# A change to a kernel

A Trainium2 kernel in raw Bass. Each change is traced through the code before it is run; then its result is given, and at the end why.

## The inputs

From the reference program:

~~~python
D_MODEL = 1024
BATCH = 1
SEQ = 256
DEPTH = 2
GRID_W = 64
CTX_LEN = 256
EPS = 1e-6
ROPE_BASE = 10000.0
ATTN_BLOCK = 128
A_HEADS = 4
A_DK = 128
A_DV = 128
A_WIDTH = A_HEADS * A_DK
HGRN_CHUNK = 16
B_HEADS = 4
B_HALF = 64
B_DV = 2 * B_HALF
B_WIDTH = B_HEADS * B_DV
EVEN_IN = 5 * A_WIDTH + 3 * B_WIDTH
C_HEADS = 16
C_KV_HEADS = 4
C_HEAD_DIM = 64
C_WINDOW = 128
ODD_IN = (C_HEADS + 2 * C_KV_HEADS) * C_HEAD_DIM
N_EXPERTS = 16
N_GROUPS = 4
EXPERTS_PER_GROUP = N_EXPERTS // N_GROUPS
TOP_K = 2
D_EXPERT = 1024
MOE_BLOCK = 128
N_EVEN = (DEPTH + 1) // 2
N_ODD = DEPTH // 2
F32 = jnp.float32
DEPTH_2 = 1
F_GROUP_W = 128
F_WIDTH = D_MODEL // 2
F_GROUPS = F_WIDTH // F_GROUP_W
D_INNER = (3 * D_MODEL) // 2
SSD_HEAD_DIM = 64
SSD_HEADS = D_INNER // SSD_HEAD_DIM
SSD_GROUPS = 4
D_STATE = 128
CONV_W = 3
CHUNK = 128
CONV_CH = D_INNER + 2 * SSD_GROUPS * D_STATE
N_BRANCH = 2
P_IN = F_WIDTH + D_INNER + CONV_CH + 2 * SSD_HEADS + N_BRANCH * D_MODEL
EC_FACTOR = 2
def setup_inputs(seed=0):
    out = dict(first_inputs(seed))
    for name, value in second_inputs(seed + 1).items():
        if name != "x":
            out[name + "_2"] = value
    return out
def setup_inputs(seed=0):
    import zlib
    import numpy as np
    out = dict(_drawn_inputs(seed))
    spreads = {}
    factors = {'hgrn_lb_logits': 3.872,
     'hgrn_onorm_g': 3.215,
     'swa_sink': 8.0,
     'norm_ffn_post_2': 4.029,
     'd_skip_2': 2.953}
    for name, (base, spread) in spreads.items():
        noise = np.random.default_rng([zlib.crc32(name.encode()), seed]).standard_normal(out[name].shape)
        drawn = base * np.exp(spread * noise) if base else spread * noise
        out[name] = __import__('jax').numpy.asarray(drawn.astype(out[name].dtype))
    for name, factor in factors.items():
        out[name] = (out[name] * factor).astype(out[name].dtype)
    return out
~~~

## The kernel

This version passes the check below. Parts that the changes do not touch are left out, as marked.

~~~python
import math
import numpy as np
import concourse.bass as bass
from concourse import mybir
P = 128
D = 1024
NS = 5
SLOT = 8 * 512
F32 = mybir.dt.float32
U32 = mybir.dt.uint32
I32 = mybir.dt.int32
F32R = mybir.dt.float32r
ALU = mybir.AluOpType
ACT = mybir.ActivationFunctionType
AX = mybir.AxisListType
EPS = 1e-6
BIG = 1e30
XROWS = 23 * P
C_ID, C_LE, C_LT, C_GE, C_COS, C_SIN, C_ROT, C_NF, C_NB = 0, 128, 256, 384, 512, 768, 1024, 1152, 1280
C_IOTA, C_ONE, C_EX, C_GW, C_REP, C_SUM = 1408, 1440, 1441, 1457, 1461, 1473
C_KEEP = 1489
# ... lines 22 to 58 left out
        for d, (even, odd) in enumerate(((near, t32), (t32, near))):
# ... lines 60 to 76 left out
        self.sem, self.base, self.step = sem, base, step
# ... lines 78 to 82 left out
    def new(self, name, by, step=1):
        idle = self.idle.setdefault(by, [])
        if idle:
            sem, base = idle.pop(0)
        else:
            self.made += 1
            sem, base = self.nc.alloc_semaphore(f"{name}_{self.made}"), 0
        sig = Sig(sem, base, step)
        sig.by = by
        return sig
# ... lines 93 to 97 left out
        self.eng, self.sem, self.n = eng, sem, 0
    def add(self, ins):
        ins.then_inc(self.sem, 1)
        self.n += 1
# ... lines 102 to 107 left out
class Pieces:
    def __init__(self):
        self.rows, self.at = [], {}
        self.slot, self.use, self.prev, self.order, self.count = [], [], [], [], {"pe": 0, "dve": 0}
    def add(self, key, src, by, k=8, width=512):
        self.at[key] = len(self.rows)
        self.rows.append((src, by, k, width))
        self.order.append(self.count[by])
        self.count[by] += 1
    def place(self, slots, start, end, extra=(), once=(), first=0):
        uses = {}
        for s in self.slot:
            uses[s] = uses.get(s, 0) + 1
        free = [(s, None) for s in slots]
        going = start
        for n in range(start, end):
            if n == first:
                free += [(s, None) for s in extra]
            if not free:
                while self.slot[going] in once:
                    going += 1
                free.append((self.slot[going], going))
                going += 1
            s, before = free.pop(0)
            self.slot.append(s)
            self.prev.append(before)
            self.use.append(uses.get(s, 0))
            uses[s] = uses.get(s, 0) + 1
def program(nc, I, out):
    pe, dve, act, pool, sp = nc.tensor, nc.vector, nc.scalar, nc.gpsimd, nc.sync
    S = Signals(nc)
    vs = Steps(dve, nc.alloc_semaphore("vector_step"))
# ... lines 140 to 152 left out
    def tile(name, words, at, dt=F32, parts=P):
# ... lines 154 to 161 left out
    X = fixed("X", 4 * D).rearrange("p (c d) -> p c d", c=4)
    MOD = fixed("MOD", D, parts=12)
    KC = fixed("KC", C_KEEP + 7)[:, 0:C_KEEP]
    ones = fixed("ones", P)
    CT = fixed("CT", 32)
    CP = fixed("CP", 672).rearrange("p (a c n) -> p a c n", a=2, c=8)
# ... lines 168 to 174 left out
    ident = KC[:, C_ID:C_ID + P]
    PS = nc.alloc_psum_tensor("PS", [P, 4096], F32)[:, :]
    def bank(i, n=1):
        return PS[:, i * 512:(i + n) * 512]
    def room(name, words, at, dt=F32, parts=P):
        assert at + words <= ROOM, (name, at + words)
        return tile(name, words, A0 + at, dt, parts)
# ... lines 182 to 192 left out
    def mm(o, l, r, start, stop, **kw):
        return pe.matmul(o, l, r, start=start, stop=stop, **kw)
    W = Pieces()
# ... lines 196 to 199 left out
    def add_ada(tag, w, js):
        for h in range(2):
            for j in js:
                W.add((tag, j, h), cols(w, 1024 * j + 512 * h), "pe")
    PAIRS = (("g", 0), ("g", 1), ("u", 0), ("u", 1), ("d", 0), ("d", 1))
    add_ada("ada0", ada[0], range(2))
    for n in range(4):
# ... lines 207 to 213 stand in the diff
        W.add(("wo", n), cols(wo, 512 * n), "dve")
    def add_half_rows(key, w):
        for h in range(2):
            W.add(key + (h,), cols(w, 0, k0=512 * h, k=4, width=D), "dve", k=4, width=D)
# ... lines 218 to 220 left out
                add_half_rows((0, e, m), moe[m][0, e])
        if e:
            add_half_rows((0, e - 1, "d"), moe["d"][0, e - 1])
# ... lines 224 to 231 stand in the diff
    end1 = len(W.rows)
    w2 = I["w_in_2"][0]
    W.add(("dt", 0), cols(w2, 4608, width=48), "pe", width=48)
# ... lines 235 to 248 left out
    moe2 = len(W.rows)
    last_experts = {"g": I["w_e_gate_2"], "u": I["w_e_up_2"], "d": I["w_e_down_2"]}
    for g in range(4):
        for m in "gud":
            for e0 in (4 * g, 4 * g + 2):
                for h in range(2):
                    for e in (e0, e0 + 1):
# ... lines 256 to 262 stand in the diff
    cut_high = S.new("cut_high", "act")
    cut_low = S.new("cut_low", "dve")
    unit_done = S.new("unit_done", "pe")
    wide_slots = {}
    def piece(key):
        n = W.at[key]
        s, (_, _, k, width) = W.slot[n], W.rows[n]
        a = ring_t[:, s * SLOT:(s + 1) * SLOT] if s < NS else wide_slots[s]
        return chunked(a[:, 0:k * width], k), n
    def piece_unit(key, q):
        n = W.at[key]
        s = W.slot[n]
        a = ring_t[:, s * SLOT:(s + 1) * SLOT] if s < NS else wide_slots[s]
# ... lines 276 to 292 left out
    def sync_pieces(start, end):
        for n in range(start, end):
            src, by, k, width = W.rows[n]
            before = W.prev[n]
            if before is not None and W.rows[before][1] == "pe":
                sp.wait_ge(*consumed(before))
            elif before is not None:
                sp.wait_ge(*cut_low(last_unit[before]))
            dst, _ = piece(next_key[n])
            sp.dma_start(dst, src).then_inc(landed(n)[0], 16)
    next_key = {n: key for key, n in W.at.items()}
    class Cut:
        def __init__(self, first, n, bufs, source=None, sigs=None):
# ... lines 306 to 314 left out
        def scalar(self, i):
# ... lines 316 to 319 left out
            if i >= len(self.bufs):
                act.wait_ge(*self.done(self.first + i - len(self.bufs)))
            act.copy(self.bufs[i % len(self.bufs)][0], w).then_inc(self.high.sem, 1)
        def vector(self, i):
            if i >= self.n:
                return
            w, _ = self.weights(i)
# ... lines 327 to 329 left out
        def tensor_T(self, i, outs, parts, q):
# ... lines 331 to 333 left out
            for j, o in enumerate(outs):
                sl = slice(j * P, (j + 1) * P)
# ... lines 336 to 361 left out
    def two(a):
        return a.rearrange("p (c t) -> p c t", c=2)
    def of_chunk(parts, c):
        return tuple((lambda k, a=a: a[:, k, c * P:(c + 1) * P]) for a in parts)
    def normed(chunks, shift, scale, U, HT, rs, squares, there=(), mod_there=()):
        n = len(chunks)
        groups = [r for r in range(2) if any(c // 2 == r for c in chunks)]
        nb = 4 * len(groups)
        MT = chunked(column(1880, 96), 8)
        squared, rooted, odd = S.new("squared", "act"), S.new("rooted", "act"), S.new("odd_turned", "act")
# ... lines 372 to 374 left out
        turned = S.new("turned", "pe")
# ... lines 376 to 381 left out
        class stage:
# ... lines 383 to 401 left out
            def vector_mean():
# ... lines 403 to 407 left out
                dve.tensor_scalar(rs[:, 0:n], rs[:, 0:n], 1.0 / D, EPS, ALU.mult, ALU.add).then_inc(meant.sem, 1)
# ... lines 409 to 411 left out
            def vector_rows():
# ... lines 413 to 415 left out
                for i in range(0, n, 2):
                    dve.tensor_scalar(U[:, chunks[i], :], X[:, chunks[i], :], rs[:, i:i + 1], None, ALU.mult).then_inc(even_made.sem, 1)
            def vector_out():
                dve.wait_ge(*mod_kept(0))
                for t in range(0, nb, 2):
                    dve.wait_ge(*turned(t))
# ... lines 422 to 435 left out
            def tensor_turn(banks):
                for t in banks:
# ... lines 438 to 448 left out
                    last.then_inc(turned.sem, 1)
# ... lines 450 to 452 left out
            ready = (even(nb // 2 - 1), odd(nb // 2 - 1))
# ... lines 454 to 456 left out
        S.retire(nb // 2, odd, even)
        S.retire(nb, turned)
# ... lines 459 to 463 left out
    def to_row(src):
        return src.rearrange("(a b) -> a b", a=1)
    def to_all(src, n):
# ... lines 467 to 473 stand in the diff
            ("ada0", 0, I["ada_b"][0], ((2, I["norm_mix_g"][0]), (8, I["norm_ffn_g"][0])), M0, range(2, 6)),
            ("ada1", 0, I["ada_b"][1], ((2, I["norm_mix_g"][1]), (8, I["norm_ffn_g"][1])), M1, range(6)),
            ("ada2", 1, I["b_mod_2"][0], ((2, I["norm_mix_pre_2"][0]), (4, I["norm_mix_post_2"][0]),
                                          (8, I["norm_ffn_pre_2"][0]), (10, I["norm_ffn_post_2"][0])), M2, range(6))):
# ... lines 478 to 527 stand in the diff
        sums, GB, _ = mod_tiles(u)
# ... lines 529 to 538 stand in the diff
        _, _, _, _, dst, js, h = MODS[u]
        _, GB, _ = mod_tiles(u)
        for _ in js:
            yield
        act.wait_ge(*mod_done(u))
        act.dma_start(dst[:, 512 * h:512 * h + 512], GB).then_inc(mod_out.sem, 16)
        yield
    def all_of(g):
        for _ in g:
            pass
    def in_turns(*parts):
        parts = list(parts)
        while parts:
            for g in list(parts):
                for _ in g:
                    break
# ... lines 555 to 561 stand in the diff
        for n, name in enumerate(("c", "c_ctx", "c_2", "c_ctx_2")):
            v = I[name] if name in ("c_ctx", "c_ctx_2") else I[name][0]
            sp.dma_start(c_rows[8 * n:8 * n + 8, :], v.rearrange("(a b) -> a b", b=P)).then_inc(c_in.sem, 16)
        sp.dma_start(KC, I["consts"][:, 0:C_KEEP]).then_inc(consts_in.sem, 16)
        sp.dma_start(X[:, 0:2, :], I["x"][0].rearrange("(c p) d -> p c d", p=P)).then_inc(x_in.sem, 16)
        sp.dma_start(X[:, 2:4, :], I["ctx"][0].rearrange("(c p) d -> p c d", p=P)).then_inc(x_in.sem, 16)
        sync_pieces(0, end0)
    def front_tensor():
        pe.wait_ge(*c_in(3))
        pe.wait_ge(*consts_in(0))
        pe.transpose(bank(7)[:, 0:32], c_rows, ident[0:32, 0:32]).then_inc(c_turned.sem, 1)
        normed0.tensor_turn(range(6))
        pe.wait_ge(*c_set(3))
        for u in range(2):
            all_of(mod_tensor(u))
# ... lines 577 to 582 left out
    def front_vector():
        dve.memset(ones, 1.0)
        dve.memset(CP, 0.0).then_inc(ones_set.sem, 1)
# ... lines 586 to 588 left out
        for half in range(2):
            for r in range(2):
                dve.tensor_copy(CP[:, half, :, 10 + r], CT[:, 16 * half + 8 * r:16 * half + 8 * r + 8]).then_inc(c_set.sem, 1)
# ... lines 592 to 610 left out
    part_tiles = [room("parts", 4096, 9984 + 4096 * i, F32R) for i in range(2)]
# ... lines 612 to 618 left out
    lbr, on, lg, lb, oml, t8 = small(128), small(128), small(24), small(8), small(8), small(8)
# ... lines 620 to 632 left out
    def part_scalar(HT, HP, q):
        sl = slice(2 * q, 2 * q + 2)
        act.copy(HP[0][:, sl, :], HT[:, sl, :]).then_inc(part_high.sem, 1)
    def part_vector(HT, HP, q):
        sl = slice(2 * q, 2 * q + 2)
# ... lines 638 to 744 left out
    def level_tiles(d, c):
        _, _, ee, kk, qq, _, _, _ = hgrn_tiles[d]
        return (ee, (FF, FB)[d][:, c, :, :].rearrange("p h t -> p (h t)")), (qq, kk)
    def hgrn_vector(d):
# ... lines 749 to 842 left out
    def hgrn_scalar(d):
# ... lines 844 to 858 left out
        for step, c in enumerate(chunk_order(d)):
            es, _ = level_tiles(d, c)
# ... lines 861 to 873 left out
                    ins.then_inc(R["exped"].sem, 1)
# ... lines 875 to 881 left out
            for i in range(4):
                sl = slice(32 * i, 32 * i + 32)
# ... lines 884 to 892 left out
            act.copy(tA, hgrn_bank(d, 10 * step + 8)).then_inc(R["t_taken"].sem, 1)
            yield
    def hgrn_tensor(d):
# ... lines 896 to 898 left out
        for step, c in enumerate(chunk_order(d)):
            Qf = Q[:, c, :, :].rearrange("p h t -> p (h t)")
            _, ws = level_tiles(d, c)
            yield
            for i in range(10):
                if 1 <= i < 9:
# ... lines 905 to 924 left out
                    else:
                        for h in range(4):
                            for j in range(4):
                                sl = slice(32 * j, 32 * j + 32)
                                last = mm(b[sl, 32 * h:32 * h + 32], h4(kl)[:, h, sl], h4(ql)[:, h, sl], True, True)
                    last.then_inc(R["scored"].sem, 1)
# ... lines 931 to 940 left out
            yield
# ... lines 942 to 945 left out
            for h in range(4):
                last = pe.transpose(b[:, h, :], h4(kk)[:, h, :], ident)
            last.then_inc(R["t_made"].sem, 1)
            yield
            b = h4(hgrn_bank(d, 10 * step + 9))
            pe.wait_ge(*R["t_taken"](step))
            for h in range(4):
# ... lines 953 to 971 stand in the diff
        R = recur[d]
        S.retire(4, R["forget"], R["key"], R["summed"], R["o_taken"], R["logged"], R["end_exp"], R["o_made"])
        S.retire(28, R["diff"], R["weighed"], R["exped"])
        S.retire(24, R["gathered"])
        S.retire(32, R["scored"])
# ... lines 977 to 982 left out
    ss = small(16)
    ht_in, mod_back = S.new("ht_in", "act_q", 16), S.new("mod_back", "pool_q", 16)
# ... lines 985 to 991 stand in the diff
        squares = hgrn_tiles[1]
        for c in allc:
            vs.add(dve.tensor_tensor(squares[c], O[:, c, :], O[:, c, :], ALU.mult))
        dve.wait_ge(*vs.now)
        for c in allc:
            vs.add(dve.tensor_reduce(ss[:, 4 * c:4 * c + 4], h4(squares[c]), AX.X, ALU.add))
# ... lines 998 to 1002 left out
        for c in allc:
            for h in range(4):
                sl = slice(h * P, (h + 1) * P)
                dve.scalar_tensor_tensor(out=G[:, c, sl], in0=O[:, c, sl], scalar=ss[:, 4 * c + h:4 * c + h + 1], in1=on,
# ... lines 1007 to 1013 stand in the diff
    onorm_gpsimd()
    act.wait_ge(*ht_in(0))
# ... lines 1016 to 1028 left out
    lam_in, sub_in, xp_zero = (S.new(n, "pool_q", 16) for n in ("lambda_in", "subln_in", "zeroed"))
# ... lines 1030 to 1035 left out
    NZ = XROWS // P
    def project_b_gpsimd():
# ... lines 1038 to 1042 left out
        for dst, n in [(XP, n) for n in range(NZ)] + [(YP, n) for n in range(16, NZ)]:
            pool.dma_start(dst[n * P:(n + 1) * P, :].rearrange("p (a b) -> p a b", a=4),
                           zeros.unsqueeze(1).to_broadcast([P, 4, 256])).then_inc(xp_zero.sem, 16)
    def project_b_scalar():
        for q in range(4):
            act.copy(HP2[0][:, 2 * q:2 * q + 2, :], HT[:, 2 * q:2 * q + 2, :]).then_inc(part_high.sem, 1)
# ... lines 1049 to 1051 left out
        for n in range(4):
            for q in range(4):
                cutB.scalar(4 * n + q + 2)
            if n == 0:
# ... lines 1056 to 1061 left out
                act.activation(l2, l2, ACT.Exp).then_inc(lam_exped.sem, 1)
# ... lines 1063 to 1106 left out
    def part_vector2(q):
        sl = slice(2 * q, 2 * q + 2)
        dve.wait_ge(*part_high(q))
        dve.tensor_tensor(HP2[1][:, sl, :], HT[:, sl, :], HP2[0][:, sl, :].bitcast(F32), ALU.subtract).then_inc(part_low.sem, 1)
    def project_b_tensor():
        def rope(src, i, b):
            pe.wait_ge(*raw(i))
            mm(b[:, 0:256], KC[:, C_ROT:C_ROT + P], src, True, True).then_inc(rope_made.sem, 1)
# ... lines 1115 to 1143 left out
    aT = [room("weights_T", 512, 16128 + 512 * i) for i in range(2)]
    small_top[0] = 392
    sts = [small(8) for _ in range(4)]
    ss = small(16)
    scored, maxed = S.new("scored", "pe"), S.new("maxed", "dve")
    exped, mixed = S.new("exped", "act"), S.new("mixed", "dve")
    turned, valued = S.new("turned", "pe"), S.new("valued", "pe")
    even_taken, odd_taken, y_taken = S.new("even_taken", "dve"), S.new("odd_taken", "act"), S.new("y_taken", "dve")
# ... lines 1152 to 1162 stand in the diff
            k0, nk = keys_of(qi)
            if u > 1:
                pe.wait_ge(*exped(u - 2))
            for m in range(2):
                pr = slice(64 * m, 64 * m + 64)
                mm(bank(2 * (u % 2) + m)[:, 0:nk], QA[pr, h, qi * P:(qi + 1) * P], KA[pr, h, k0:k0 + nk],
                   True, True).then_inc(scored.sem, 1)
        def turn(u):
# ... lines 1171 to 1173 left out
            if u > 1:
                pe.wait_ge(*(even_taken, odd_taken)[u % 2](u // 2 - 1))
            for j in range(nk // P):
                last = pe.transpose(b[:, j * P:(j + 1) * P], Pm[0][u % 4][:, j * P:(j + 1) * P], ident)
            last.then_inc(turned.sem, 1)
        def values(u):
            qi, h = divmod(u, 4)
            k0, nk = keys_of(qi)
            pe.wait_ge(*(even_taken, odd_taken)[u % 2](u // 2))
            if h == 0 and qi > 1:
                pe.wait_ge(*y_taken(qi - 2))
# ... lines 1185 to 1187 left out
            last.then_inc(valued.sem, 1)
        staggered(16, scores, None, None, turn, values)
    def diff_scalar():
        def exps(u):
            nk, st = keys_of(u // 4)[1], sts[u % 4]
            act.wait_ge(*maxed(u))
            for m in range(2):
                ins = act.activation(Pm[m][u % 4][:, 0:nk], bank(2 * (u % 2) + m)[:, 0:nk], ACT.Exp,
                                     bias=st[:, m:m + 1], scale=0.125, accum_out=st[:, 2 + m:3 + m])
            ins.then_inc(exped.sem, 1)
        def take(u):
            nk = keys_of(u // 4)[1]
            if u % 2:
                act.wait_ge(*turned(u))
                if u > 1:
                    act.wait_ge(*valued(u - 2))
                act.copy(aT[1][:, 0:nk], bank(5)[:, 0:nk]).then_inc(odd_taken.sem, 1)
# ... lines 1205 to 1207 left out
    def diff_vector():
        def maxima(u):
            nk, st = keys_of(u // 4)[1], sts[u % 4]
            if u > 3:
                dve.wait_ge(*turned(u - 4))
            for m in range(2):
                dve.wait_ge(*scored(2 * u + m))
                vs.add(dve.tensor_reduce(st[:, m:m + 1], bank(2 * (u % 2) + m)[:, 0:nk], AX.X, ALU.max))
            dve.wait_ge(*vs.now)
            dve.tensor_scalar(st[:, 0:2], st[:, 0:2], -0.125, None, ALU.mult).then_inc(maxed.sem, 1)
        def mix(u):
            nk, st = keys_of(u // 4)[1], sts[u % 4]
            a0, a1 = (Pm[m][u % 4][:, 0:nk] for m in range(2))
            dve.wait_ge(*exped(u))
# ... lines 1222 to 1225 left out
        def take(u):
# ... lines 1227 to 1232 left out
        def keep(u):
# ... lines 1234 to 1249 left out
        for c in allc:
            for h in range(4):
                sl = slice(h * P, (h + 1) * P)
# ... lines 1253 to 1302 left out
    def wo_vector():
        for t in range(8):
            c, j = t // 2, 4 * (t % 2)
            sl = slice(c * P, (c + 1) * P)
# ... lines 1307 to 1314 left out
        for h in range(2):
            for q in range(4):
                cutW.vector(4 * h + q + 2)
            sl = slice(h * 512, h * 512 + 512)
# ... lines 1319 to 1337 left out
    def routed(layer, chunks, BL, zeroed, resume):
# ... lines 1339 to 1347 left out
        parts = room("logit_parts", 512, 8192)[:, 0:nch * P]
# ... lines 1349 to 1409 left out
        def route_scalar():
            def rows(ts):
# ... lines 1412 to 1513 left out
        order = (("g", 0), ("g", 1), ("u", 0), ("u", 1), ("d", 0), ("d", 1))
        class Blocks:
# ... lines 1516 to 1545 left out
            def unit(self, i):
                m, j = divmod(i, 24)
                w, there, _ = self[m, "gud"[j // 8], j // 4 % 2]
# ... lines 1549 to 1592 left out
        def wide_product(B, m, mt, ks=range(8)):
            first = 2 * "gud".index(mt)
# ... lines 1595 to 1613 left out
        def wide_hidden(B, m):
            dve.wait_ge(*B.cut.through(B.first_unit(m, "u") + 7))
            for h in range(2):
                sl = slice(h * 512, h * 512 + 512)
# ... lines 1618 to 1729 left out
        def narrow_pair(B, m, mt, T, b):
            for part in range(2):
                w, there, _ = B[m, mt, part]
# ... lines 1733 to 1882 left out
        fg = room("final_g", D, 8192)
        groups = sorted({c // 2 for c in chunks})
        row_in = [S.new(f"row_in_{i}", "pool_q", 16) for i in range(nch)]
        mod_in2 = S.new("mod_next", "pool_q", 16)
        fg_in = S.new("final_in", "pool_q", 16) if layer else None
        gate_spread, scaled = S.new("gate_spread", "pe"), S.new("scaled", "act")
        gained, x_squared = S.new("gained", "dve"), S.new("x_squared", "act")
        def combine_gpsimd():
            after_meeting(pool, after_more)
            for i, c in enumerate(chunks):
                for k in range(2):
                    pool.indirect_dma_start(
                        out=R[2 * i + k], out_offset=None, in_=YP[:, :],
                        in_offset=bass.IndirectOffsetOnAxis(ap=DST[:, k * nch + i:k * nch + i + 1], axis=0)
# ... lines 1897 to 1902 stand in the diff
            for r in groups:
                for h in range(2):
                    last = mm(bank(2 * r + h), ident[0:12, 10 + r:11 + r].to_broadcast([12, P]),
                              MOD[:, h * 512:h * 512 + 512], True, True)
                last.then_inc(gate_spread.sem, 1)
        def combine_scalar():
# ... lines 1909 to 1911 left out
            for i, c in enumerate(chunks):
# ... lines 1913 to 1915 left out
                act.activation(SQ, X[:, c, :], ACT.Square, accum_out=XS[:, c:c + 1]).then_inc(x_squared.sem, 1)
        def combine_vector():
            for i, c in enumerate(chunks):
# ... lines 1919 to 1921 left out
                dve.wait_ge(*gate_spread(groups.index(c // 2)))
                vs.settle(dve.tensor_tensor(a, a, bank(2 * (c // 2), 2), ALU.mult))
                dve.tensor_tensor(X[:, c, :], X[:, c, :], a, ALU.add).then_inc(gained.sem, 1)
# ... lines 1925 to 1928 left out
        sp.wait_ge(*row_in[0 if layer else nch - 1](1))
        sync_pieces(*resume)
        for eng in (pe, act, dve):
            meet(eng)
        S.retire(2, *row_in)
# ... lines 1934 to 1940 stand in the diff
    KK = chunked(room("KK", 2048, 6144), 4)
    VC = chunked(room("VC", 1024, 8192), 4)
# ... lines 1943 to 1949 stand in the diff
    sts = [small(8) for _ in range(4)]
    swa_in, sink_in = S.new("window_in", "pool_q", 16), S.new("sink_in", "pool_q", 16)
    projected, rope_made = S.new("projected", "pe"), S.new("rope_made", "pe")
    raw, roped = S.new("raw", "act"), S.new("roped", "dve")
    norm1 = normed(allc, 0, 2, H, HT, XS, None, mod_there=(mod_there,))
    def qkv_done(u):
        return consumed(W.at["qkv", u // 4 if u < 8 else 2]) if u in (3, 7, 15) else projected(u - (u > 3) - (u > 7))
    def qkv_dst(u):
        return QC[:, u, :] if u < 8 else KK[:, u - 8, :] if u < 12 else VC[:, u - 12, :]
    def qkv_gpsimd():
        after_meeting(pool, met[pe].n)
        pool.dma_start(swa, two(I["consts"][:, C_SWA:C_SWA + 1024])).then_inc(swa_in.sem, 16)
        pool.dma_start(sink, to_all(I["swa_sink"][0], 16)).then_inc(sink_in.sem, 16)
    def qkv_tensor():
        def rope(r):
# ... lines 1965 to 1967 left out
            mm(bank(4 + r % 4)[:, 0:256], KC[:, C_ROT:C_ROT + P], qkv_dst(r)[:, 0:256], True, True).then_inc(rope_made.sem, 1)
# ... lines 1969 to 1988 left out
    def qkv_scalar():
        for u in range(16):
# ... lines 1991 to 1993 left out
            else:
                act.copy(qkv_dst(u), bank(u % 4)[:, 0:512 if u < 12 else 256]).then_inc(raw.sem, 1)
    def qkv_vector():
        for r in range(12):
# ... lines 1998 to 2002 left out
            vs.settle(dve.tensor_tensor(a, a, KC[:, C_COS:C_COS + 256], ALU.mult))
# ... lines 2004 to 2013 left out
    S.retire(13, projected)
    S.retire(12, rope_made, roped)
    S.retire(16, raw)
# ... lines 2017 to 2054 stand in the diff
            act.wait_ge(*biased(p))
            for i, u in enumerate(us):
# ... lines 2057 to 2088 stand in the diff
        def shares(p):
            qi, h, g, us = pair_of(p)
            st = sts[p % 4]
            dve.wait_ge(*exped(us[1]))
            vs.settle(dve.tensor_tensor(st[:, 2:4], st[:, 2:4], st[:, 4:6], ALU.add))
            vs.settle(dve.reciprocal(st[:, 2:4], st[:, 2:4]))
            for i, u in enumerate(us):
                dve.tensor_scalar(Sx[u % 4], Sx[u % 4], st[:, 2 + i:3 + i], None, ALU.mult).then_inc(shared.sem, 1)
        def take(p):
            qi, h, g, us = pair_of(p)
            if p % 2:
# ... lines 2100 to 2112 stand in the diff
    S.retire(16, biased)
    S.retire(24, odd_taken)
    S.retire(8, valued, y_taken, even_taken)
    S.retire(1, swa_in, sink_in)
    xc = (0, 1)
    gate_row = room("gate_row", D, 4096)
# ... lines 2119 to 2122 left out
    def owo_tensor():
        for h in range(2):
            last = mm(bank(6 + h), ident[0:12, 4:5].to_broadcast([12, P]), MOD[:, h * 512:h * 512 + 512], True, True)
# ... lines 2126 to 2133 left out
    def owo_scalar():
        for c in xc:
# ... lines 2136 to 2138 left out
            act.activation(SQ, X[:, c, :], ACT.Square, accum_out=XS[:, c:c + 1]).then_inc(x_squared.sem, 1)
    def owo_vector():
# ... lines 2141 to 2143 left out
        for h in range(2):
            sl = slice(h * 512, h * 512 + 512)
            for c in xc:
                k = 2 * h + c
                dve.wait_ge(*(consumed(W.at["owo", h]) if c else projected(h)))
                if k > 1:
                    dve.wait_ge(*gained(k - 2))
                dve.tensor_tensor(branch[c], bank(4 * (1 - h) + c), gate_row[:, sl], ALU.mult).then_inc(added.sem, 1)
                dve.wait_ge(*added(k))
                dve.tensor_tensor(X[:, c, sl], X[:, c, sl], branch[c], ALU.add).then_inc(gained.sem, 1)
# ... lines 2154 to 2162 left out
    x2_in, cw_in, ssd_in = S.new("x2_in", "pool_q", 16), S.new("conv_in", "pool_q", 16), S.new("ssd_in", "pool_q", 16)
    def second_inputs_gpsimd():
        after_meeting(pool, met[pe].n)
        pool.dma_start(X[:, 2:4, :], I["ctx_2"][0].rearrange("(c p) d -> p c d", p=P)).then_inc(x2_in.sem, 16)
# ... lines 2167 to 2169 left out
        pool.dma_start(alog, to_all(I["a_log_2"][0].rearrange("a b -> (a b)"), 48)).then_inc(ssd_in.sem, 16)
        pool.dma_start(dsk, to_all(I["d_skip_2"][0], 24)).then_inc(ssd_in.sem, 16)
    def wide_ring_sync():
# ... lines 2173 to 2179 stand in the diff
    small_top[0] = 0
    last_scaled, last_rooted, last_normed = S.new("last_scaled", "dve"), S.new("last_rooted", "act"), S.new("last_normed", "dve")
    def last_norm_vector():
        dve.tensor_scalar(XS[:, 0:2], XS[:, 0:2], 1.0 / D, EPS, ALU.mult, ALU.add).then_inc(last_scaled.sem, 1)
# ... lines 2184 to 2186 left out
        for c in xc:
            dve.scalar_tensor_tensor(out=X[:, c, :], in0=X[:, c, :], scalar=XS[:, c:c + 1], in1=fg,
# ... lines 2189 to 2216 left out
    even_taken, odd_taken = S.new("even_taken", "dve"), S.new("odd_taken", "act")
# ... lines 2218 to 2223 left out
    def conv_tensor():
# ... lines 2225 to 2234 left out
        def turn(ch):
# ... lines 2236 to 2242 left out
        def sums(ch):
# ... lines 2244 to 2260 left out
    def conv_scalar():
# ... lines 2262 to 2272 left out
        def take(ch):
# ... lines 2274 to 2276 left out
        def sums(ch):
# ... lines 2278 to 2284 left out
        act.activation(U, U, ACT.Ln, bias=1.0)
# ... lines 2286 to 2288 left out
    def conv_vector():
        def mix(ch):
            T = 512 if ch < 16 else 256
            a, b = cv[ch % 4], bank(ch % 4)
            rows = [(a[:, 0:256].rearrange("p (r t) -> p r t", r=4), b[:, 0:256].rearrange("p (r t) -> p r t", r=4), 64)]
# ... lines 2294 to 2304 left out
        def take(ch):
# ... lines 2306 to 2308 left out
        def sums(ch):
# ... lines 2310 to 2352 left out
        for k, (way, d, c, first) in enumerate(STATES):
# ... lines 2354 to 2367 left out
        for k, (way, d, c, first) in enumerate(STATES):
# ... lines 2369 to 2445 left out
    def within_scalar(c):
        for u in range(12):
# ... lines 2448 to 2451 left out
            for hh in range(2):
                for d in range(2):
                    col = c * 48 + d * 24 + 2 * u + hh
                    sl = slice((hh * 2 + d) * P, (hh * 2 + d + 1) * P)
# ... lines 2456 to 2476 left out
        def add(u):
            g = u // 3
            if u % 3 == 2:
                y = Y2[:, c, g * 384:(g + 1) * 384]
                dve.wait_ge(*y_made(12 * c + u))
                dve.tensor_tensor(y, y, bank(4 + g % 2)[:, 0:384], ALU.add).then_inc(y_added.sem, 1)
# ... lines 2483 to 2510 left out
    even_taken, odd_taken = S.new("even_taken", "dve"), S.new("odd_taken", "act")
# ... lines 2512 to 2586 left out
    even_taken, odd_taken = S.new("even_taken", "dve"), S.new("odd_taken", "act")
# ... lines 2588 to 2594 left out
        return consumed(W.at[PIECE_ENDS[k]]) if k in PIECE_ENDS else made(k - sum(e < k for e in PIECE_ENDS))
# ... lines 2596 to 2670 left out
    even_taken, odd_taken = S.new("even_taken", "dve"), S.new("odd_taken", "act")
# ... lines 2672 to 2777 left out
    parts = room("logit_parts", 256, 13312)
# ... lines 2779 to 2789 left out
    even_taken, odd_taken = S.new("even_taken", "dve"), S.new("odd_taken", "act")
# ... lines 2791 to 2905 left out
    even_taken, odd_taken, gate_spread = S.new("even_taken", "dve"), S.new("odd_taken", "act"), S.new("gate_spread", "pe")
# ... lines 2907 to 3017 left out
~~~

## The check

Each version is built for the chip and then run in the instruction-level simulator with its race detector on. The run must end, and the outputs must be finite and agree with the reference within bounds. A version can fail by a data race, a semaphore race, a deadlock, NaN or inf, wrong values, a read of memory that it has not written, or a refusal by the build. The simulator fills memory that was never written with NaN and refuses most reads of bytes that still belong to an earlier tile.

## Change 1, to the kernel above

~~~diff
--- before.py
+++ after.py
@@ -207,7 +207,6 @@
         W.add(("in", n), cols(win, 512 * n), "dve")
     add_ada("ada0", ada[0], range(2, 6))
     add_ada("ada1", ada[1], range(6))
-    add_ada("ada2", I["w_mod_2"][0], range(6))
     for n in range(4, 8):
         W.add(("in", n), cols(win, 512 * n), "dve")
     for n in range(2):
@@ -224,8 +223,10 @@
     end0 = len(W.rows)
     for n in range(3):
         W.add(("qkv", n), cols(I["odd_w_qkv"][0], 512 * n), "pe")
+    add_ada("ada2", I["w_mod_2"][0], range(6))
     for n in range(2):
         W.add(("owo", n), cols(I["odd_w_out"][0], 512 * n), "pe")
+    moe1 = len(W.rows)
     for e in range(16):
         for m, h in PAIRS:
             W.add((1, e, m, h), cols(moe[m][1, e], 0, k0=512 * h, k=4, width=D), "pe", k=4, width=D)
@@ -256,7 +257,7 @@
                         W.add((2, e, m, h), cols(last_experts[m][0, e], 0, k0=512 * h, k=4, width=D), "pe", k=4, width=D)
     end2 = len(W.rows)
     W.place(range(NS), 0, end0)
-    W.place(range(NS), end0, end1, extra=(5, 6, 7), first=end0 + 2 * NS)
+    W.place(range(NS), end0, end1, extra=(5, 6, 7), first=moe1 + NS)
     W.place(range(NS), end1, end2, extra=(8, 9), once=(9,), first=moe2 + NS)
     landed_sems = [nc.alloc_semaphore(f"piece_landed_{n}") for n in range(10)]
     used = S.new("piece_used", "pe")
@@ -467,7 +468,7 @@
         return to_row(src).to_broadcast([P, n])
     h4 = lambda a: a.rearrange("p (h t) -> p h t", h=4)
     allc = (0, 1, 2, 3)
-    mod_place = {u: room("mod_place", 1536, 9984 if u < 2 else 12032) for u in (0, 2)}
+    mod_place = [room("mod_place", 1536, at) for at in (9984, 14336, 12032, 12032, 12032, 12032, 19456, 19456)]
     MODS = []
     for tag, half, bias, gains, dst, js in (
             ("ada0", 0, I["ada_b"][0], ((2, I["norm_mix_g"][0]), (8, I["norm_ffn_g"][0])), None, range(2)),
@@ -478,50 +479,54 @@
         for h in range(2):
             MODS.append((tag, half, bias, gains, dst, js, h))
     mod_loads = [0]
-    for m in MODS:
-        mod_loads.append(mod_loads[-1] + 1 + 2 * len(m[3]))
+    for u, m in enumerate(MODS):
+        mod_loads.append(mod_loads[-1] + (1 + 2 * len(m[3]) if u != 1 else 0))
     mod_set = S.new("mod_ones", "pool")
-    mod_in = S.new("mod_in", "pool_q", 16)
+    mod_in, mod_in_second = S.new("mod_in", "pool_q", 16), S.new("mod_in_second", "pool_q", 16)
     mod_taken, mod_done = S.new("mod_taken", "dve"), S.new("mod_done", "dve")
     mod_summed = S.new("mod_summed", "pe")
     mod_out = S.new("mod_out", "act_q", 16)
     def mod_tiles(u):
-        place = mod_place[0 if u < 2 else 2]
+        place = mod_place[u]
         return place[:, 0:512], place[0:12, 512:1024], place[0:6, 1024:1536]
+    def mod_banks(u):
+        return (bank(6), bank(7)) if u < 6 else (bank(7), bank(7))
     def mod_gpsimd(u):
         _, _, bias, gains, _, _, h = MODS[u]
         _, GB, br = mod_tiles(u)
         sl = slice(512 * h, 512 * h + 512)
-        if u:
+        loaded = mod_in_second if u == 1 else mod_in
+        if u > 1:
             pool.wait_ge(*mod_done(u - 1))
         if u > 2:
             pool.wait_ge(*mod_out(u - 3))
         pool.memset(GB, 1.0).then_inc(mod_set.sem, 1)
         pool.wait_ge(*mod_set(u))
-        pool.dma_start(br, bias.rearrange("(a b) -> a b", b=D)[:, sl]).then_inc(mod_in.sem, 16)
+        pool.dma_start(br, bias.rearrange("(a b) -> a b", b=D)[:, sl]).then_inc(loaded.sem, 16)
         for row, g in gains:
             for r in range(2):
-                pool.dma_start(GB[row + r:row + r + 1, :], to_row(g)[:, sl]).then_inc(mod_in.sem, 16)
+                pool.dma_start(GB[row + r:row + r + 1, :], to_row(g)[:, sl]).then_inc(loaded.sem, 16)
     def mod_tensor(u):
         tag, half, _, _, _, js, h = MODS[u]
         sums, _, br = mod_tiles(u)
+        groups, whole = mod_banks(u)
         for j in js:
             w, n = piece((tag, j, h))
             pe.wait_ge(*landed(n))
             if j == js[0] and u:
-                pe.wait_ge(*mod_taken(u - 1))
+                pe.wait_ge(*(mod_taken if u < 6 else mod_done)(u - 1))
             for c in range(8):
                 q = c % 4
-                last = mm(bank(6)[32 * q:32 * q + 32, :], CP[:, half, c, 10 - 2 * j:42 - 2 * j], w[:, c, :],
+                last = mm(groups[32 * q:32 * q + 32, :], CP[:, half, c, 10 - 2 * j:42 - 2 * j], w[:, c, :],
                           j == js[0] and c < 4, j == js[-1] and c > 3, skip_group_check=True)
             last.then_inc(used.sem, 1)
             yield
         pe.wait_ge(*mod_taken(u))
-        pe.wait_ge(*mod_in(mod_loads[u + 1] - 1))
+        pe.wait_ge(*(mod_in_second(4) if u == 1 else mod_in(mod_loads[u + 1] - 1)))
         if u:
             pe.wait_ge(*mod_done(u - 1))
-        mm(bank(7)[0:12, :], KC[:, C_SUM:C_SUM + 12], sums, True, False)
-        mm(bank(7)[0:12, :], KC[0:6, C_REP:C_REP + 12], br, False, True).then_inc(mod_summed.sem, 1)
+        mm(whole[0:12, :], KC[:, C_SUM:C_SUM + 12], sums, True, False)
+        mm(whole[0:12, :], KC[0:6, C_REP:C_REP + 12], br, False, True).then_inc(mod_summed.sem, 1)
         yield
     def mod_vector(u):
         tag, _, _, _, dst, js, h = MODS[u]
@@ -529,10 +534,10 @@
         for _ in js:
             yield
         dve.wait_ge(*consumed(W.at[tag, js[-1], h]))
-        dve.tensor_copy(sums, bank(6)).then_inc(mod_taken.sem, 1)
+        dve.tensor_copy(sums, mod_banks(u)[0]).then_inc(mod_taken.sem, 1)
         o = MOD[:, 512 * h:512 * h + 512] if dst is None else GB
         dve.wait_ge(*mod_summed(u))
-        dve.scalar_tensor_tensor(out=o, in0=bank(7)[0:12, :], scalar=KC[0:12, C_ONE:C_ONE + 1], in1=GB,
+        dve.scalar_tensor_tensor(out=o, in0=mod_banks(u)[1][0:12, :], scalar=KC[0:12, C_ONE:C_ONE + 1], in1=GB,
                                  op0=ALU.add, op1=ALU.mult).then_inc(mod_done.sem, 1)
         yield
     def mod_scalar(u):
@@ -555,7 +560,7 @@
                 else:
                     parts.remove(g)
     c_in, consts_in, x_in = (S.new(n, "sp_q", 16) for n in ("c_in", "consts_in", "x_in"))
-    c_rows = room("c_rows", P, 11520, parts=32)
+    c_rows = room("c_rows", P, 13568, parts=32)
     ones_set, c_set = S.new("ones_set", "dve"), S.new("c_set", "dve")
     c_turned, c_made = S.new("c_turned", "pe"), S.new("c_made", "act")
     def front_sync():
@@ -953,19 +958,19 @@
                 last = mm(b[:, h, :], h4(tA)[:, h, :], V[:, c, h * P:(h + 1) * P], True, True)
             last.then_inc(R["s_made"].sem, 1)
             yield
-    def mods(one):
-        for u in range(2, 8):
+    def mods(one, us):
+        for u in us:
             yield from one(u)
     def hgrn_gpsimd():
         after_meeting(pool, 1)
         for d in range(2):
             pool.memset(hgrn_tiles[d][5], 0.0).then_inc(cleared.sem, 1)
-        for u in range(2, 8):
+        for u in range(2, 6):
             mod_gpsimd(u)
     hgrn_gpsimd()
-    in_turns(hgrn_tensor(0), hgrn_tensor(1), mods(mod_tensor))
-    in_turns(hgrn_vector(0), hgrn_vector(1), mods(mod_vector))
-    in_turns(hgrn_scalar(0), hgrn_scalar(1), mods(mod_scalar))
+    in_turns(hgrn_tensor(0), hgrn_tensor(1), mods(mod_tensor, range(2, 6)))
+    in_turns(hgrn_vector(0), hgrn_vector(1), mods(mod_vector, range(2, 6)))
+    in_turns(hgrn_scalar(0), hgrn_scalar(1), mods(mod_scalar, range(2, 6)))
     for eng in (pe, act, dve):
         meet(eng)
     for d in range(2):
@@ -985,7 +990,7 @@
     sq_summed, sq_rooted = S.new("o_squared", "dve"), S.new("o_rooted", "act")
     def onorm_scalar():
         act.dma_start(HT.rearrange("p c t -> p (c t)"), HD).then_inc(ht_in.sem, 16)
-        act.wait_ge(*mod_out(5))
+        act.wait_ge(*mod_out(3))
         act.wait_ge(*sq_summed(0))
         act.activation(ss, ss, ACT.Sqrt).then_inc(sq_rooted.sem, 1)
     def onorm_vector():
@@ -1007,7 +1012,7 @@
                                          op0=ALU.mult, op1=ALU.mult)
     def onorm_gpsimd():
         after_meeting(pool, 2)
-        pool.wait_ge(*mod_out(5))
+        pool.wait_ge(*mod_out(3))
         pool.dma_start(MOD[4:12, :], M0[4:12, :]).then_inc(mod_back.sem, 16)
     onorm_scalar()
     onorm_vector()
@@ -1152,11 +1157,14 @@
     sq_summed, sq_rooted = S.new("y_squared", "dve"), S.new("y_rooted", "act")
     def keys_of(qi):
         return (0, 512) if qi < 2 else (256, 256)
-    def staggered(n, *stages):
+    def staggered_turns(n, *stages):
         for i in range(n + len(stages) - 1):
             for k, stage in enumerate(stages):
                 if stage and 0 <= i - k < n:
                     stage(i - k)
+            yield
+    def staggered(n, *stages):
+        all_of(staggered_turns(n, *stages))
     def diff_tensor():
         def scores(u):
             qi, h = divmod(u, 4)
@@ -1897,6 +1905,7 @@
                     ).then_inc(row_in[i].sem, 16)
             if layer:
                 pool.dma_start(fg, to_all(I["final_norm_g"], D)).then_inc(fg_in.sem, 16)
+                pool.wait_ge(*mod_out(5))
             pool.wait_ge(*gate_spread(len(groups) - 1))
             pool.dma_start(MOD, (M1, M2)[layer]).then_inc(mod_in2.sem, 16)
         def combine_tensor():
@@ -1934,7 +1943,7 @@
         S.retire(len(groups), gate_spread)
         S.retire(nch, scaled, gained, x_squared)
         return mod_in2(0), fg_in(0) if layer else None, fg
-    mod_there, _, _ = routed(0, allc, P, xp_zero(2 * NZ - 17), (end0, end0 + 10))
+    mod_there, _, _ = routed(0, allc, P, xp_zero(2 * NZ - 17), (end0, moe1 + NS))
     HT = chunked(room("HT", 8 * 512, 0), 8)
     H = chunked(room("H", 4 * D, 4096), 4)
     QC = chunked(room("QC", 2048, 4096), 8)
@@ -1943,7 +1952,7 @@
     YT1 = chunked(room("YT1", 8 * 256, 9216), 8)
     swa = two(room("window", 1024, 11264))
     Sx = [room("weights", 512, 12288 + 512 * i) for i in range(4)]
-    aT = [[room("weights_T", 512, 14336 + 2048 * i + 512 * j) for j in range(4)] for i in range(2)]
+    aT = [room("weights_T", 2048, 14336 + 2048 * i) for i in range(2)]
     rope_t = room("rope", 256, 18944)
     small_top[0] = 0
     sink = small(16)
@@ -2017,38 +2026,42 @@
     scored, masked, biased, exped = (S.new(n, by) for n, by in (("scored", "pe"), ("masked", "dve"), ("biased", "dve"), ("exped", "act")))
     shared, turned, valued = S.new("shared", "dve"), S.new("turned", "pe"), S.new("valued", "pe")
     even_taken, odd_taken, y_taken = S.new("even_taken", "dve"), S.new("odd_taken", "act"), S.new("y_taken", "act")
-    value_bank = bank(7)[:, 0:256]
     def pair_of(p):
         return p // 8, p % 8 * 2, p // 2, (2 * p, 2 * p + 1)
+    def taken(u):
+        return odd_taken(3 * (u // 4) + u % 4) if u % 4 < 3 else even_taken(u // 4)
+    def value_bank(g):
+        return bank(6)[:, 256 * (g % 2):256 * (g % 2) + 256]
     def window_tensor():
         def scores(p):
             qi, h, g, us = pair_of(p)
-            if p:
-                pe.wait_ge(*exped(2 * p - 2))
+            if p > 1:
+                pe.wait_ge(*exped(2 * p - 3))
             for i, u in enumerate(us):
                 pr = slice(64 * i, 64 * i + 64)
-                mm(bank(u % 3), QC[pr, h // 2, qi * P:(qi + 1) * P], KK[pr, h // 4, :], True, True).then_inc(scored.sem, 1)
+                mm(bank(u % 4), QC[pr, h // 2, qi * P:(qi + 1) * P], KK[pr, h // 4, :], True, True).then_inc(scored.sem, 1)
         def turn(p):
             qi, h, g, us = pair_of(p)
             for i, u in enumerate(us):
                 pe.wait_ge(*shared(u))
+                if u > 1:
+                    pe.wait_ge(*taken(u - 2))
                 for j in range(4):
-                    if g and (h + i) % 4 == 0:
-                        pe.wait_ge(*(odd_taken(3 * g - 3 + j) if j < 3 else even_taken(g - 1)))
-                    last = pe.transpose(bank(3 + j)[:, (h + i) % 4 * P:((h + i) % 4 + 1) * P], Sx[u % 4][:, j * P:(j + 1) * P], ident)
+                    last = pe.transpose(bank(4 + i)[:, j * P:(j + 1) * P], Sx[u % 4][:, j * P:(j + 1) * P], ident)
                 last.then_inc(turned.sem, 1)
         def values(p):
             qi, h, g, us = pair_of(p)
             if p % 2:
+                pe.wait_ge(*odd_taken(3 * g + 2))
+                pe.wait_ge(*even_taken(g))
                 if g:
                     pe.wait_ge(*y_taken(g - 1))
                 for j in range(4):
-                    pe.wait_ge(*(odd_taken(3 * g + j) if j < 3 else even_taken(g)))
                     for odd in range(2):
-                        last = mm(value_bank[64 * odd:64 * odd + 64, :], VC[:, j, 64 * (h // 4):64 * (h // 4) + 64],
-                                  aT[g % 2][j].rearrange("p (a b q) -> p a b q", a=2, b=2)[:, :, odd, :], j == 0, j == 3)
+                        last = mm(value_bank(g)[64 * odd:64 * odd + 64, :], VC[:, j, 64 * (h // 4):64 * (h // 4) + 64],
+                                  aT[g % 2].rearrange("p (a b j q) -> p j a b q", a=2, b=2, j=4)[:, j, :, odd, :], j == 0, j == 3)
                 last.then_inc(valued.sem, 1)
-        staggered(16, scores, None, turn, values)
+        return staggered_turns(16, scores, None, turn, values)
     def window_scalar():
         def exps(p):
             qi, h, g, us = pair_of(p)
@@ -2057,32 +2070,32 @@
                 st = sts[p % 4]
                 if u > 3:
                     act.wait_ge(*turned(u - 4))
-                act.activation(Sx[u % 4], bank(u % 3), ACT.Exp, bias=st[:, i:i + 1], accum_out=st[:, 2 + i:3 + i])
+                act.activation(Sx[u % 4], bank(u % 4), ACT.Exp, bias=st[:, i:i + 1], accum_out=st[:, 2 + i:3 + i])
                 act.activation(st[:, 4 + i:5 + i], sink[:, h + i:h + i + 1], ACT.Exp, bias=st[:, i:i + 1]).then_inc(exped.sem, 1)
         def take(p):
             qi, h, g, us = pair_of(p)
-            if p % 2:
-                act.wait_ge(*turned(us[1]))
-                if g > 1:
-                    act.wait_ge(*valued(g - 2))
-                for j in range(3):
-                    act.copy(aT[g % 2][j], bank(3 + j)).then_inc(odd_taken.sem, 1)
+            for i, u in enumerate(us):
+                if u % 4 < 3:
+                    act.wait_ge(*turned(u))
+                    if u % 4 == 0 and g > 1:
+                        act.wait_ge(*valued(g - 2))
+                    act.copy(aT[g % 2][:, u % 4 * 512:u % 4 * 512 + 512], bank(4 + i)).then_inc(odd_taken.sem, 1)
         def keep(p):
             qi, h, g, us = pair_of(p)
             if p % 2:
                 act.wait_ge(*valued(g))
-                act.copy(YT1[:, h // 2 - 1:h // 2 + 1, qi * P:(qi + 1) * P], two(value_bank)).then_inc(y_taken.sem, 1)
-        staggered(16, exps, None, take, keep)
+                act.copy(YT1[:, h // 2 - 1:h // 2 + 1, qi * P:(qi + 1) * P], two(value_bank(g))).then_inc(y_taken.sem, 1)
+        return staggered_turns(16, exps, None, take, keep)
     def window_vector():
         def biases(p):
             qi, h, g, us = pair_of(p)
             st = sts[p % 4]
             for i, u in enumerate(us):
                 dve.wait_ge(*scored(u))
-                far = bank(u % 3)[:, (1 - qi) * P:(2 - qi) * P]
+                far = bank(u % 4)[:, (1 - qi) * P:(2 - qi) * P]
                 dve.tensor_tensor(far, far, swa[:, qi, (1 - qi) * P:(2 - qi) * P], ALU.add).then_inc(masked.sem, 1)
                 dve.wait_ge(*masked(u))
-                vs.add(dve.tensor_reduce(st[:, i:i + 1], bank(u % 3), AX.X, ALU.max))
+                vs.add(dve.tensor_reduce(st[:, i:i + 1], bank(u % 4), AX.X, ALU.max))
             dve.wait_ge(*vs.now)
             vs.settle(dve.tensor_tensor(st[:, 0:2], st[:, 0:2], sink[:, h:h + 2], ALU.max))
             dve.tensor_scalar(st[:, 0:2], st[:, 0:2], -1.0, None, ALU.mult).then_inc(biased.sem, 1)
@@ -2100,13 +2113,17 @@
                 dve.wait_ge(*turned(us[1]))
                 if g > 1:
                     dve.wait_ge(*valued(g - 2))
-                dve.tensor_copy(aT[g % 2][3], bank(6)).then_inc(even_taken.sem, 1)
+                dve.tensor_copy(aT[g % 2][:, 1536:2048], bank(5)).then_inc(even_taken.sem, 1)
         dve.wait_ge(*swa_in(0))
         dve.wait_ge(*sink_in(0))
-        staggered(16, biases, shares, take)
-    window_tensor()
-    window_scalar()
-    window_vector()
+        return staggered_turns(16, biases, shares, take)
+    def window_gpsimd():
+        for u in (6, 7):
+            mod_gpsimd(u)
+    window_gpsimd()
+    in_turns(window_tensor(), mods(mod_tensor, (6, 7)))
+    in_turns(window_scalar(), mods(mod_scalar, (6, 7)))
+    in_turns(window_vector(), mods(mod_vector, (6, 7)))
     for eng in (pe, act, dve):
         meet(eng)
     S.retire(32, scored, masked, exped, shared, turned)
@@ -2173,7 +2190,7 @@
         for i in range(3):
             wide_slots[5 + i] = room("ring", SLOT, ROOM - (3 - i) * SLOT)
         after_meeting(sp, met[pe].n)
-        sync_pieces(end0 + 2 * NS, end1)
+        sync_pieces(moe1 + NS, end1)
     second_inputs_gpsimd()
     wide_ring_sync()
     mod_there, fg_there, fg = routed(1, xc, 64, None, (end1, moe2 + NS))
~~~

### Trace

1. Hunks in order.
- Pieces: the 12 "ada2" pieces move from before `in 4..7` to between "qkv" and "owo"; `moe1` marks the first layer-1 expert piece.
- Wide slots 5, 6, 7 enter at `moe1 + NS`.
- `mod_place` becomes eight tiles: words 9984, 14336, 12032 (four times), 19456 (twice). Unit 1 gets the semaphore `mod_in_second`.
- `mod_banks`: units 6 and 7 use bank 7 only. `c_rows` moves to 13568.
- The recurrence runs units 2..5. The two `mod_out(5)` waits of the o-norm become `mod_out(3)`.
- `staggered_turns` is a generator. Pool gains `mod_out(5)` before the layer-1 MOD load. Resume ends at `moe1 + NS`.
- Window: scores in banks 0..3, transposes in 4..5, values in halves of bank 6, `aT` one tile per parity, and units 6, 7 interleaved.
- `wide_ring_sync` starts at `moe1 + NS`.

2. Piece order. From `end0`: qkv 3, ada2 12, owo 2, so `moe1 = end0 + 17` and the resume ends at `end0 + 22`. PE consumes qkv, then units 6 and 7 (h 0, js 0..5; h 1, js 0..5), then owo, then experts: the order of `add_ada`. The old `end0 + 10` was 3 + 2 + 5, so five experts still stay in the small ring. Both sync ranges and `first` agree.

3. Loads of units 0 and 1. Is there a mixed count on `mod_in`? Each has 1 + 2*2 = 5 loads. `mod_loads` is 0, 5, 5, 10, ...; unit 0 waits `mod_in(4)`, unit 1 `mod_in_second(4)`, unit 2 `mod_in(9)`. Unit 2's loads follow `pool.wait_ge(*mod_done(u - 1))`, after PE has passed unit 0's count. Units 6 and 7 add 9 each, and 7's loads follow `mod_done(6)`. The counts hold. Places 9984..11520, 13568..13696 and 14336..15872 are disjoint; the other front tiles are left out.

4. Output indices. `mod_out(k)` is unit k + 2. Unit 6 waits `mod_out(3)` (unit 5), unit 7 waits `mod_out(4)` (unit 6). M0 and M1 are complete at `mod_out(3)`, which pool waits on before reading either. M2 is read after the new `mod_out(5)`. DRAM is ordered.

5. Bank 7 in the window. Unit 6's groups use four quadrants, each starting once (j == 0, c < 4). `mod_taken(6)` follows the copy, then `whole` starts in bank 7, then the vector engine reads after `mod_summed(6)`. Unit 7's first matmul waits `mod_done(6)`, since u is not below 6. No window stage touches bank 7 any more. CP, KC and their columns are `fixed`; the slice at j = 5 is 0:32 of 42.

6. Score banks. Pair p writes banks (2p)%4 and (2p+1)%4. Pair 0 and pair 1 take 0, 1 and 2, 3; pair 2 reuses 0, 1 after `exped(1)`, and pair 15 waits `exped(27)`, the end of pair 13. The Exp of each bank precedes the increment on ScalarE's FIFO. These waits cover the reuse.

7. Transposes. Unit u writes bank 4 + u%2 after `taken(u - 2)`. u = 2: `taken(0)` = `odd_taken(0)`. u = 5: `taken(3)` = `even_taken(0)`, the vector read of bank 5. u = 31: `taken(29)` = `odd_taken(22)`. There are 24 odd and 8 even increments, as retired. In `aT`, unit u fills (u%4)*512, chunk j at j*128, so `(a b j q)` picks head 2a + b as before. `valued(g - 2)` guards the first scalar write and the vector write. Values wait `odd_taken(3g+2)`, `even_taken(g)` and `y_taken(g-1)`, so bank 6 has no reader when its other half starts.

8. Deadlock? PE round p + 2 needs takes of p - 1, reached in round p + 1 on ScalarE and VectorE after scores of p + 1. In round 6, PE waits `mod_taken(6)` with window round 6 already issued; the vector engine's round 6 needs no more than that. Unit 7 ends at round 13 of 19. The rounds progress.

9. Space. `ROOM` itself is left out. Pool's memset at 19968 may run during qkv, after the previous meeting; the printed qkv tiles end at rope 19200.

10. Who next writes 19456..20992? `wide_slots[5 + i] = room("ring", SLOT, ROOM - (3 - i) * SLOT)` covers ROOM-12288..ROOM. `room` asserts ROOM >= 20992. Fixed tiles plus ring take at least 4096+1024+1496+128+32+672+20480 = 27928 of about 53248 words, so ROOM <= 25320 and the ring begins at 13032 or lower. It covers unit 7's GB, 19968..20480 on partitions 0..11, for any possible ROOM. Pieces there have k = 4, width = 1024, so all 4096 words on all partitions are written.

11. Is the last read of GB ordered before that write? The read is `act.dma_start(dst[...], GB).then_inc(mod_out.sem, 16)` for unit 7, which finishes only when `mod_out(5)` is reached. Writers: `after_meeting(sp, met[pe].n)`, then `sync_pieces(moe1 + NS, end1)`. The first pieces take slots 5, 6, 7 with `before` None, so no consumed wait stands there. The meeting is of pe, act and dve. Act meets after issuing its DMA; nothing printed makes act wait its completion.

12. Could another wait carry it? Unit 6's DMA is covered by pool's `mod_out(4)` before unit 7. For unit 7, the only printed wait is pool's, inside `combine_gpsimd` of layer 1, long after the ring is loaded. The earlier code had `act.wait_ge(*mod_out(5))` in `onorm_scalar`, standing after the recurrence's meeting, a sign that a meeting does not cover an act-queue DMA. That wait is now `mod_out(3)`. The body of `meet` is left out. The Trainium skill's DMA page says DMAs on different queues or engines are unordered and that only the full completion count shows the data moved. So GB may be overwritten while read: a race between a DMA read and a DMA write in SBUF.

13. Weighing. Window banks, counts and pieces close. The open pair is unit 7's output DMA from GB against the sp load of a wide ring slot, lacking any printed edge. In time the owo phase probably separates them, so values would likely stay right, but the race detector looks for the edge. The forecast is a data race, with doubt left by the hidden `meet` and owo lines.

Verdict before the run: it fails with a data race (chance of passing: 37 in 100).

### Result

The version failed with a data race.

~~~text
RaceCondition: Single-core race (core 0)
WRITE(ring_130_15589) without proper synchronization with prior op READ(mod_place_20_68) that updates mod_out_11 to 96, but this WRITE only waited on mod_out_11 >= 80. Both are SDMA packets (numbered per (queue, engine) ring, over the whole run, in the order their producers registered them): prior is packets on HWDGE queue of Activation (qActDynamicHW) engines 0,1,2,3,4,5,6,7,8,9,10,11 (#23 on engine 0); current is packets on HWDGE queue of SP (qSPDynamicHW) engines 0,1,2,3,4,5,6,7,8,9,10,11,12,13,14,15 (#161 on engine 0): different DMA queues, and nothing but a waited semaphore orders packets [cut]
Prior Instruction I-15124 : ACT DMACopy wait:S[mod_done_9]>=8 out=[dt.float32@M2_set+512:[[1024, 12], [1, 512]]] in=[dt.float32@mod_place_20_68_set+512:[[1536, 12], [1, 512]]] queue=qActDynamicHW mode=Copy oob_is_err=True cce_op=AluOpType.bypass single_packet=False ant_dge_precooked=True  update:S[mod_out_11]+=16
Current Instruction I-15595 :  SP DMACopy out=[dt.float32@ring_130_15589_set:[[4096, 128], [1024, 4], [1, 1024]]] in=[dt.float32@in_moe_w_gate_set+18350080:[[1024, 128], [131072, 4], [1, 1024]]] queue=qSPDynamicHW mode=Copy oob_is_err=True cce_op=AluOpType.bypass single_packet=False ant_dge_precooked=True  update:S[piece_landed_7]+=16
~~~

## Trying a fix

Steps 11 and 12 found it. The READ of `mod_place_20_68` is unit 7's `act.dma_start` from GB into M2, raising `mod_out_11` to 96; the WRITE is SP's load of `ring_130_15589` on `piece_landed_7`, slot 7. Only 80, `mod_out(4)`, was waited for. SP needs `mod_out(5)` before wide-slot loads.

~~~diff
--- before.py
+++ after.py
@@ -2191,4 +2191,5 @@
             wide_slots[5 + i] = room("ring", SLOT, ROOM - (3 - i) * SLOT)
         after_meeting(sp, met[pe].n)
+        sp.wait_ge(*mod_out(5))
         sync_pieces(moe1 + NS, end1)
     second_inputs_gpsimd()
~~~

`mod_out(5)` is the sixth and last count of 16, 96 in all, so the wait shows that unit 7's DMA has finished reading GB before SP loads any wide slot. ScalarE issues that DMA before its meeting, so SP cannot deadlock on it, and no space total changes. The remaining risk is a retirement of `mod_out` in left-out lines, or a later race that this one hid; both look less likely than a pass. Chance of passing: 82 in 100.

The patched version passed the check.

The run confirms that this wait closes the reported race and that no later fault shows in the check; the patched version was not run on a chip. The patch cures the fault: ScalarE has already issued the DMA, and no part of the change is given up. SP's wide-slot loads now stand behind the end of unit 7's DMA, an overlap that was never safe for the slot over `GB`. The risk of a retirement in left-out lines was a guess, and it did not show.

## Why change 1 failed

Nothing orders DMAs on different queues except a waited completion semaphore, by the Trainium skill's DMA page. Before the change `act.wait_ge(*mod_out(5))` in `onorm_scalar` stood ahead of the later meetings and covered unit 7's DMA. The change moved that unit past it and lowered the wait. A chip lacks the order too, and M2 could be corrupted, though the owo phase between them likely makes that rare (not run).

The trace in hindsight. The forecast of the trace was right, and steps 11 and 12 decided it. One wording is wrong: step 2's "five experts" should be five expert pieces, fewer than the six pieces of one expert; its counts are unaffected. Recounted and holding: `moe1 = end0 + 17`, the resume end `end0 + 22`, the sum 27928, ROOM between 20992 and 25320, and `taken(29)` = `odd_taken(22)`.

Steps 11 and 12 rested on the left-out body of `meet`, and step 12 inferred from the old act wait that a meeting leaves an act-queue DMA uncovered. The failure, and the pass of the patched version with one added wait, settle that doubt. Step 13's "values would likely stay right" is a guess that no run tested alone.

To carry over. When work ending in an output DMA moves to a later phase and its completion wait is lowered with it, look for a wait, new or old, that covers that DMA's full count and is ordered before the next writer of the source tile, including slots whose first load has no earlier user.
